# A change to a kernel

A Trainium2 kernel in raw Bass. Each change is traced through the code before it is run; then its result is given, and at the end why.

## The inputs

From the reference program:

~~~python
D_MODEL = 1024
BATCH = 1
SEQ = 256
DEPTH = 2
HEAD_DIM = 64
BRANCH_WIDTH = D_MODEL
N_BRANCH = 3
SSM_INNER = BRANCH_WIDTH
SSM_HEAD_DIM = 64
SSM_HEADS = SSM_INNER // SSM_HEAD_DIM
SSM_GROUPS = 4
SSM_HEADS_PER_GROUP = SSM_HEADS // SSM_GROUPS
SSM_STATE = 128
SSM_CONV_DIM = SSM_INNER + 2 * SSM_GROUPS * SSM_STATE
CONV_WIDTH = 4
SSD_CHUNK = 128
SWA_HEADS = BRANCH_WIDTH // HEAD_DIM
SWA_KV_HEADS = 4
SWA_GROUP = SWA_HEADS // SWA_KV_HEADS
SWA_WINDOW = 128
SWA_BLOCK = 128
FOX_HEADS = BRANCH_WIDTH // HEAD_DIM
FOX_BLOCK = 128
ROPE_THETA = 10000.0
NORM_EPS = 1e-6
IN_SIZES = (SSM_CONV_DIM, SSM_INNER, SSM_HEADS,
            SWA_HEADS * HEAD_DIM, SWA_KV_HEADS * HEAD_DIM, SWA_KV_HEADS * HEAD_DIM, BRANCH_WIDTH,
            FOX_HEADS * HEAD_DIM, FOX_HEADS * HEAD_DIM, FOX_HEADS * HEAD_DIM, FOX_HEADS, BRANCH_WIDTH,
            N_BRANCH * D_MODEL)
N_IN = sum(IN_SIZES)
DEPTH_2 = 1
MEM_LEN = 256
SSM_WIDTH = 512
SSM_GROUP = 16
SSM_STATE_2 = 64
def setup_inputs(seed=0):
    out = dict(first_inputs(seed))
    for name, value in second_inputs(seed + 1).items():
        if name != "x":
            out[name + "_2"] = value
    return out
def setup_inputs(seed=0):
    import zlib
    import numpy as np
    out = dict(_drawn_inputs(seed))
    spreads = {}
    factors = {'sinks': 3.731,
     'g_mem_2': 8.0,
     'lam_re_2': 64.0,
     'log_dt_2': 173.504,
     'c_im_2': 28.816,
     'g_q_2': 26.126,
     'g_k_2': 35.378,
     'g_qm_2': 6.594,
     'g_km_2': 7.961,
     'b_group_2': 52.976,
     'b_expert_2': 36.951,
     'lam_im_2': 8.0,
     'b_re_2': 8.0,
     'b_im_2': 8.0,
     'c_re_2': 8.0,
     'w_glu_2': 4.385,
     'g_ffn_2': 6.909}
    for name, (base, spread) in spreads.items():
        noise = np.random.default_rng([zlib.crc32(name.encode()), seed]).standard_normal(out[name].shape)
        drawn = base * np.exp(spread * noise) if base else spread * noise
        out[name] = __import__('jax').numpy.asarray(drawn.astype(out[name].dtype))
    for name, factor in factors.items():
        out[name] = (out[name] * factor).astype(out[name].dtype)
    return out
~~~

## The kernel

This version passes the check below. Parts that the changes do not touch are left out, as marked.

~~~python
from contextlib import ExitStack
from dataclasses import dataclass
import itertools
import numpy as np
import concourse.bass as bass
from concourse import mybir
F32 = mybir.dt.float32
F32R = mybir.dt.float32r
BF16 = mybir.dt.bfloat16
I32 = mybir.dt.int32
ALU = mybir.AluOpType
ACT = mybir.ActivationFunctionType
AX = mybir.AxisListType.X
ADD, SUB, MUL, MAX, MIN = ALU.add, ALU.subtract, ALU.mult, ALU.max, ALU.min
P = 128
D = 1024
S = 256
T = S // P
KD = D // P
# ... lines 20 to 23 left out
LATER, STRUCK = 1e37, -1e38
LAYERS = 2
AHEAD = 3
PK = 2
CH = 512
# ... lines 29 to 34 left out
HEADS, HD = 16, 64
# ... lines 36 to 41 left out
ST = SG * SN // P
TOPK = min(256, S // 4)
EXP, FF = 32, 512
# ... lines 45 to 52 left out
ROWS = [rows_for(r, skip) for r, skip in zip(BLOCK_RANK, BLOCK_SKIP)]
WAYS = [P // n for n in ROWS]
LOAD = [RANKS.index(r) for r in BLOCK_RANK]
SLOTS = 2 * S
SLOT_QUARTERS = SLOTS // 256
LAST_START = [SLOTS - n for n in ROWS]
SKIP = 1048576.0
MAMBA = [2, 2, 2, 2, 1] * 2 + [1, 3, 1, 1, 1] + [1] * 9 + [1, 1, 1]
WINDOW = [3, 1, 3, 1, 1, 1] + [1] * 18 + [1]
FORGET = [1, 1] + [1] * 18 + [1]
# ... lines 63 to 71 stand in the diff
    for _ in range(head):
        next(main)
    for share in shares:
        next(side)
# ... lines 76 to 81 left out
def run(steps):
    for _ in steps:
        pass
def braid(main, **sides):
    for side, pieces in BRAID:
# ... lines 87 to 99 left out
    def __call__(self, sem, by=1):
        self.n[sem.name] = self.n.get(sem.name, 0) + by
        return self.n[sem.name]
class Own:
    def __init__(self, engine, sem):
        self.engine, self.sem, self.n = engine, sem, {}
        self.last = None
    def did(self, inst, sem=None, value=None):
        sem = self.sem if sem is None else sem
        if value is None:
            value = self.n.get(sem.name, 0) + 1
        self.n[sem.name] = value
        inst.then_inc(sem, 1)
        self.last = (sem, value)
    def prev(self):
        sem, value = self.last
        self.engine.wait_ge(sem, value)
class Banks:
    def __init__(self, slots):
        self.slots, self.at = slots, 0
    def turn(self):
        self.at += 1
        return self.slots[(self.at - 1) % len(self.slots)]
# ... lines 123 to 155 left out
def build(nc, d, out):
    ctx = ExitStack()
    with ctx:
        starts = {}
        def sb(name, cols, dt=F32):
            starts[name] = -(-nc.sbuf_base // 32) * 32
            return ctx.enter_context(nc.sbuf_tensor(name, [P, cols], dt))
        def over_tile(name, cols, tile, skip=0, dt=F32R):
            return nc.alloc_sbuf_tensor_at(name, [P, cols], dt, offset=starts[tile] + 4 * skip)
        def sem(name):
            return ctx.enter_context(nc.semaphore(name))
# ... lines 167 to 176 left out
        full = [sem(f"full{i}") for i in range(8)]
        drained = [sem(f"drained{i}") for i in range(8)]
# ... lines 179 to 185 left out
        y_a_ready, rope_ready, lf_ready, merged_ready, rot_ready, sel_ready, y_dsa_done, heads_ready, v_ready, states_ready, gelu_ready, y_ssm_done = (
            sem(n) for n in ("y_a_ready", "rope_ready", "lf_ready", "merged_ready", "rot_ready", "sel_ready", "y_dsa_done", "heads_ready",
                             "v_ready", "states_ready", "gelu_ready", "y_ssm_done"))
# ... lines 189 to 195 stand in the diff
        router_ready, gained_made, token_factor, in_counting = (sem(n) for n in ("router_ready", "gained_made", "token_factor", "in_counting"))
        order_in, order_ready, in_blocks, silu_made, hid_done = (sem(n) for n in ("order_in", "order_ready", "in_blocks", "hidden_silu", "hid_done"))
        last_in, rows_cleared, ends_summed = (sem(n) for n in ("last_in", "rows_cleared", "ends_summed"))
# ... lines 199 to 205 left out
        merged = sb("merged", T * D)
        R = [sb(f"r{i}", T * D) for i in range(11)]
# ... lines 208 to 213 left out
        scratch = [sb(f"scratch{i}", CH) for i in range(4)]
# ... lines 215 to 217 left out
        pos_f = sb("positions", T + S)
        rows2 = sb("rows2", 64 * 2 + 128 * 2 + NGRP + EXP)
        selmask = sb("selected_mask", T * S, BF16)
        bank_all = ctx.enter_context(nc.psum_tensor("bank", [P, 8 * CH], F32))
# ... lines 222 to 234 left out
        h_flat, y_flat = (over_tile(n + "_all", KD * S, n + "_hi", 0, F32) for n in ("h", "y"))
        h_all, y_all = by_k(h_flat[:, :], KD), by_k(y_flat[:, :], KD)
        spare = [over_tile(f"spare{i}", T * D, f"w_hi{i}", 0, F32) for i in range(4)] + [over_tile(f"spare_{n}", T * D, n, 0, F32) for n in ("h_lo", "y_lo")]
# ... lines 238 to 283 left out
        def cols_of(tag, w, c0, n, dst3, dcol, kind="plain", scale=None, lhs=hT, whole=False):
            got = []
# ... lines 286 to 290 left out
        def mix_of(tag, y3, n_k, wg, wp, bias, first, lhs=None, **ready):
# ... lines 292 to 295 left out
            got = []
# ... lines 297 to 302 left out
        def out_of(tag, w, ready, whole=False, scale=None):
            yk = yT
            sp = split(tag, m3, yk, KD, ready)
            sp.by_columns = True
            sp.scale = scale
            return [Chunk((tag, i), yk, w[:, n0:n0 + CH], KD, CH, "residual", split=sp if i == 0 else None, needs=sp, whole=whole, three=whole,
                          dst=lambda t, n0=n0: x3[:, t, n0:n0 + CH]) for i, n0 in enumerate(range(0, D, CH))]
# ... lines 310 to 320 left out
        state = R[10][:, 0:D]
# ... lines 322 to 335 left out
        gates_half = [over_tile(f"gates_{n}", LAYERS * G, "merged", (i + 1) * P)[:, :] for i, n in enumerate(("hi", "lo"))]
# ... lines 337 to 359 left out
        kmv = tok(R[4][:, :])
# ... lines 361 to 364 left out
        qT_m, kT_m = by_k(R[8][:, 0:D], 4), by_k(R[8][:, D:2 * D], 4)
# ... lines 366 to 371 stand in the diff
        gained = tok(R[0][:, :])
        QUARTERS = [(half, t) for half in range(2) for t in range(T)]
        e2 = {}
        e2["kmv"] = cols_of("kmv", d["w_mem_kv"], 0, 2 * CH, kmv, 0, lhs=mem_pair)
        for c in e2["kmv"]:
# ... lines 377 to 384 left out
        def mix2(i, tag, y3, wup, lhs=None, first=False, **ready):
# ... lines 386 to 389 left out
            products = [Chunk(((tag, 2), "branch", n), yk, d[wup][:, n * CH:(n + 1) * CH], 4, CH, "branch", first=first, whole=True,
                              split=sp if n == 0 else None, needs=sp, dst=lambda t, n=n: m3[:, t, n * CH:(n + 1) * CH], gate=lambda t, n=n: place(n, t)) for n in range(2)]
            return gates, products
        u2, q2, kvi2, qm2 = (cols_of(n, w2, c0, c, dst, o, **of_h) for n, c0, c, dst, o in
                             (("u2", U2, CH, u3, 0), ("q2", Q2, CH, qk, 0), ("kvi", KVI2, QM2 - KVI2, qk, CH), ("qm", QM2, CH, qm3, 0)))
        (gates_d, products_d), (gates_m, products_m) = mix2(1, "dsa", y_dsa, "w_up_dsa", first=True, heads="dsa"), mix2(2, "mem", y_m, "w_up_mem", heads="mem")
# ... lines 396 to 403 stand in the diff
                pieces.append((c.src.rearrange("p (k n) -> p k n", k=KD), c.n, KD))
# ... lines 405 to 409 left out
        for l in range(LAYERS):
            for stage in ("first", "mamba", "window", "forget", "last"):
# ... lines 412 to 418 stand in the diff
                if c.three:
# ... lines 420 to 424 left out
        def step_of(x, kind, j):
            if kind == "down":
# ... lines 427 to 433 stand in the diff
        for x in range(BLOCKS):
# ... lines 435 to 438 left out
        xs = by_k(over_tile("xs", KD * SLOTS, "r4", 0, F32)[:, :], KD)
# ... lines 440 to 448 left out
        last_by_token = scratch[1][:, :].rearrange("p (w t d s) -> p w t d s", w=2, t=T, d=2)
# ... lines 450 to 456 stand in the diff
        slots = over_tile("slots", T * SLOTS, "scratch0")[:, :].rearrange("p (t s) -> p t s", t=T)
# ... lines 458 to 465 left out
        both = chosen_bf[:, :].rearrange("p (c e) -> p c e", c=2)
# ... lines 467 to 470 left out
        start_f, before, beyond = (bias_rows[1][:, 248 + 38 * i:248 + 38 * i + BLOCKS] for i in range(3))
# ... lines 472 to 492 left out
        acc, used_at, last_pv = {}, {}, {}
# ... lines 494 to 503 left out
        def tensor_program(e):
            nx = Awaited()
            bulk, bulk2, ssm_banks, work, mixed = Banks([0, 1, 2, 3]), Banks([0, 1]), Banks([2, 3]), Banks([4, 5, 6]), Banks([7])
            score_banks, turn_bank = Banks([4, 5]), Banks([6])
            n_piece, n_used, n_bias = [0], [0], [0]
            def take(ring, key):
                b = ring.turn()
                uses[b] += 1
                if uses[b] > 1:
                    e.wait_ge(drained[b], uses[b] - 1)
                acc[key] = (b, uses[b])
                return b, banks[b]
            def await_drained(key):
                b, n = acc[key]
                e.wait_ge(drained[b], n)
# ... lines 519 to 565 left out
            def dense(chunks):
                for c in chunks:
# ... lines 568 to 581 left out
                    if c.whole:
                        mine = []
                        for i in range(T * c.n_k // PK):
# ... lines 585 to 599 left out
                            if k0 + PK == c.n_k:
                                done.then_inc(full[b], 1)
# ... lines 602 to 607 left out
                    got = [take(bulk, (c.name, t)) for t in range(T)]
# ... lines 609 to 615 left out
                    for k0 in range(0, c.n_k, c.pk):
# ... lines 617 to 622 left out
                        for t, (b, bank) in enumerate(got):
# ... lines 624 to 627 left out
                            if ends:
                                done.then_inc(full[b], 1)
                        if ends:
                            used_at[n] = (full[got[1][0]], acc[(c.name, 1)][1])
# ... lines 632 to 645 stand in the diff
                        for j in range(2):
                            last[j].then_inc(full[got[j][0]], 1)
                    if 1 <= i <= len(units):
                        t, h0 = units[i - 1]
                        n = 2 * keys_of(t) // P
                        for j in range(2):
                            await_drained(("sc", tag, i - 1, j))
                        p = p_buf[(i - 1) % 2]
                        b, bank = take(turn_bank, ("pt", tag, i - 1))
                        for j in range(n):
                            done = e.transpose(bank[:, j * P:(j + 1) * P], p[:, j * P:(j + 1) * P], ident)
                        done.then_inc(full[b], 1)
                    if i >= 2:
                        t, h0 = units[i - 2]
                        kb = keys_of(t) // P
                        await_drained(("pt", tag, i - 2))
                        pT = pT_buf[i % 2]
                        for j in range(2):
                            h = h0 + j
                            g = (t, h // per_bank)
                            if g not in filled:
                                filled[g] = 0
                                take(mixed, ("pv", tag) + g)
                                last_pv[tag] = g
                            b, n = acc[("pv", tag) + g]
                            c = (h % per_bank) * dv
                            for kk in range(kb):
                                done = e.matmul(banks[b][:, c:c + dv], pT[:, (j * kb + kk) * P:(j * kb + kk + 1) * P], v_of(h, kk),
                                                start=(kk == 0), stop=(kk == kb - 1))
                            filled[g] += 1
                            if filled[g] == per_bank:
                                done.then_inc(full[b], 1)
                    yield
            def mamba(l):
                for half in range(2):
                    await_drained((((f"xbc{half}", l), 1), 1))
                    transposes(("raw", l, half), blocks_of(xbc[half], KD))
                    if half == 0:
# ... lines 684 to 687 left out
                        done.then_inc(full[b], 1)
# ... lines 689 to 737 left out
            def window(l):
# ... lines 739 to 747 left out
                def products(h, t, dst, alone):
                    keys, par = (t + 1) * P, HD * (h % 2)
# ... lines 750 to 756 left out
            def forget(l):
# ... lines 758 to 772 left out
                def products(h, t, dst, alone):
                    keys, par = (t + 1) * P, HD * (h % 2)
# ... lines 775 to 789 left out
            def first(l):
# ... lines 791 to 813 left out
            def sparse():
# ... lines 815 to 819 left out
                for t in range(T):
                    for par in range(2):
# ... lines 822 to 825 left out
                        done.then_inc(full[b], 1)
                    yield
                e.wait_ge(sel_ready, T)
                def products(h, t, dst, alone):
                    par = 64 * (h % 2)
# ... lines 831 to 835 left out
            def memory():
# ... lines 837 to 839 left out
                transposes(("kTm",), blocks_of(kmv[:, :, 0:CH], 4))
                yield
                await_drained(("kTm", 1))
# ... lines 843 to 849 stand in the diff
                await_drained(("uT", 1))
                def inputs(u):
                    k, j2 = divmod(u, 2)
                    e.wait_ge(in_b[k % 2], 32 * (k // 2 + 1))
                    for w in range(2):
                        b, bank = take(ssm_banks, ("bu", k, j2, w))
                        for j in range(2):
                            done = e.matmul(bank[:, j * S:(j + 1) * S], quarter_mats(k)[w][:, 2 * j2 + j, :], uT[:, k, :], start=True, stop=True)
                        done.then_inc(full[b], 1)
                def outputs(k):
                    e.wait_ge(states_ready, k + 1)
# ... lines 861 to 866 left out
                    done.then_inc(full[b], 1)
# ... lines 868 to 880 left out
                for k in range(0, 4, 2):
# ... lines 882 to 885 left out
                    done.then_inc(full[b], 1)
                yield
            def turn_quarter(q):
                half, t = QUARTERS[q]
                await_drained((("out2", half), t))
# ... lines 891 to 912 left out
            def moe():
# ... lines 914 to 984 left out
                for i in range(4):
                    await_drained(("xs", 0, i))
                for x in range(BLOCKS):
# ... lines 988 to 998 left out
                    if x == 3:
# ... lines 1000 to 1005 left out
                        done.then_inc(full[b], 1)
                turn_hidden(BLOCKS - 1)
                await_drained(("last",))
# ... lines 1009 to 1020 left out
                for t in range(T):
                    for n in range(2):
                        weighted(1, t, n, banks[acc[("end", t, n)][0]]).then_inc(ends_summed, 1)
            for l in range(LAYERS):
# ... lines 1025 to 1030 left out
                if l < LAYERS - 1:
                    weave(dense(L[l]["last"]), next_norm(l + 1), n_pieces(L[l]["last"]), NEXT)
                else:
                    weave(dense(L[l]["last"]), prepare(), n_pieces(L[l]["last"]), PREPARE)
            e.wait_ge(mem_lo, 4)
            run(dense(e2["kmv"]))
# ... lines 1037 to 1044 stand in the diff
        def vector_program(v):
            nx = Awaited()
            o = Own(v, own_dve)
            n_silu = [0]
            def await_full(key):
                b, n = acc[key]
                v.wait_ge(full[b], n)
                return b, n, banks[b]
            def await_drained(key):
                b, n = acc[key]
                v.wait_ge(drained[b], n)
            def tt(out_, a, b, op, sem=None, value=None):
                o.did(v.tensor_tensor(out_, a, b, op), sem, value)
            def ts(out_, a, s1, s2, op0, op1=None, sem=None, value=None):
                o.did(v.tensor_scalar(out_, a, s1, s2, op0) if op1 is None else v.tensor_scalar(out_, a, s1, s2, op0, op1), sem, value)
            def stt(out_, a, s1, b, op0, op1, sem=None, value=None):
                o.did(v.scalar_tensor_tensor(out_, a, s1, b, op0, op1), sem, value)
# ... lines 1062 to 1085 left out
            def split_half(s, half):
                for j in range(T):
# ... lines 1088 to 1091 left out
                    tt(by_k(scratch[2 + j][:, :], 4), by_k(bank[:, :], 4), bc(small_cols[:, s.col0 + 4 * half:s.col0 + 4 * half + 4], P), MUL, drained[b], n)
# ... lines 1093 to 1178 left out
            def dense(chunks):
                for c in chunks:
                    if c.split is not None:
                        do_split(c.split)
                    for k0 in range(0, c.n_k, c.pk):
                        feed(n_piece[0] + AHEAD)
                        n_piece[0] += 1
                        if c.whole and 2 * (k0 + c.pk) == c.n_k:
                            evict(c, [0])
                        if k0 + c.pk == c.n_k:
                            evict(c, [1] if c.whole else range(T))
                        yield
# ... lines 1191 to 1327 left out
            def attention(tag, units, heads, dv, keys_of, y3, stats_of, sink=None, gated=False):
                mx_all, sum_all = stats_of
                per_bank = min(CH // dv, heads)
                filled = {}
                for i in range(len(units) + 2):
                    if i < len(units):
                        t, h0 = units[i]
                        for j in range(2):
                            await_full(("sc", tag, i, j))
                        c = t * heads + h0
                        mx = mx_all[:, c:c + 2]
                        two = bank_all[:, 4 * CH:6 * CH].rearrange("p (h k) -> p h k", h=2)
                        o.did(v.tensor_reduce(mx, two[:, :, 0:keys_of(t)], AX, MAX))
                        o.prev()
                        if sink is not None:
                            tt(mx, mx, sink[:, h0:h0 + 2], MAX)
                            o.prev()
                        ts(mx, mx, -1.0, None, MUL, sem=max_made)
                    if i >= 2:
                        t, h0 = units[i - 2]
                        for j in range(2):
                            g = (t, (h0 + j) // per_bank)
                            filled[g] = filled.get(g, 0) + 1
                            if filled[g] == per_bank:
                                first = g[1] * per_bank
                                finish(tag, g, t, first, i - 2, heads, dv, per_bank, y3, mx_all, sum_all, sink, gated)
                    yield
            def finish(tag, g, t, h0, unit, heads, dv, nh, y3, mx_all, sum_all, sink, gated):
# ... lines 1356 to 1364 left out
                else:
                    for j in range(2):
                        await_drained(("sc", tag, unit, j))
# ... lines 1368 to 1374 left out
                if gated:
# ... lines 1376 to 1378 left out
                    tt(dst, dst, bank[:, 0:nh * dv], MUL, drained[b], n)
                else:
                    b, n, bank = await_full(("pv", tag) + g)
                    tt(d3, bank[:, 0:nh * dv].rearrange("p (h c) -> p h c", h=nh), bc(sm, dv), MUL, drained[b], n)
# ... lines 1383 to 1476 left out
            def turns():
                first = by_k(R[8][:, 0:512], 2 * ST)
# ... lines 1479 to 1488 left out
                tt(first[:, ST:2 * ST, :], steps, bc(thn, 16), MUL)
                o.prev()
                tt(first[:, 0:ST, :], steps, bc(tht, 16), MUL)
                o.prev()
                ts(whole, first, ROUND, None, ADD)
                o.prev()
# ... lines 1495 to 1500 stand in the diff
                    part = slice(4 * i, 4 * i + 4)
                    tt(turn[:, i * D:(i + 1) * D].rearrange("p (s a b) -> p s a b", s=4, a=16), a16[:, part, :].unsqueeze(3).to_broadcast([P, 4, 16, 16]),
                       b1[:, part, :].unsqueeze(2).to_broadcast([P, 4, 16, 16]), ADD)
                o.prev()
# ... lines 1505 to 1515 stand in the diff
                await_drained((("q2", 0), 1))
                await_drained((("kvi", 0), 1))
                def heads(x3_, n):
                    return x3_[:, :, 0:HD * n].rearrange("p t (h c) -> p t h c", c=HD)
                ss, r, tmp = head_stats
                x9 = heads(qk, 9)
# ... lines 1522 to 1546 left out
                o.did(v.tensor_copy(rot[:, :, 576:640], rot[:, :, 512:576]))
                o.did(v.tensor_copy(rot[:, :, 960:1024], rot[:, :, 896:960]), rot_ready)
# ... lines 1549 to 1584 stand in the diff
                yield from attention("dsa", UNITS_DSA, 8, HD, lambda t: S, y_dsa, att["dsa"])
            def memory():
                ts(g_qm, g_qm, 128 ** -0.5, None, MUL)
                o.prev()
                await_drained((("kmv", 1), 1))
# ... lines 1590 to 1592 left out
                def heads(x3_):
# ... lines 1594 to 1611 left out
            def ssm():
# ... lines 1613 to 1616 left out
                def unit(u):
# ... lines 1618 to 1624 left out
                    (b0, n0, bank0), (b1, n1, bank1) = await_full(("bu", k, j2, 0)), await_full(("bu", k, j2, 1))
# ... lines 1626 to 1633 left out
                    tt(tm, bre, es, MUL, drained[b0], n0)
# ... lines 1635 to 1868 left out
            def moe():
# ... lines 1870 to 1884 left out
                for x in range(BLOCKS + 1):
# ... lines 1886 to 1898 left out
                    if x == 4:
                        b, n, bank = await_full(("last",))
# ... lines 1901 to 1913 left out
            def first(l):
# ... lines 1915 to 1947 left out
            for t in range(T):
                stt(x3[:, t, :], x3[:, t, :], r[:, t:t + 1], R[9][:, 0:D], MUL, MUL, scaled_made)
            feed(n_piece[0] + AHEAD + 2)
# ... lines 1951 to 1963 stand in the diff
        def scalar_program(a):
# ... lines 1965 to 1968 left out
            def await_full(key):
                b, n = acc[key]
                a.wait_ge(full[b], n)
                return b, banks[b]
            def await_drained(key):
                b, n = acc[key]
                a.wait_ge(drained[b], n)
            def feed(upto):
                while n_fed[0] <= min(upto, len(pieces) - 1):
# ... lines 1978 to 1986 left out
                    if n == first_late + 3:
                        b, k = acc[((("ssm", 2), "branch", 1), T - 1)]
                        a.wait_ge(full[b], k)
                    a.copy(halves(n)[0], raw_of(n)).then_inc(w_hi, 1)
            def rsqrt(r, x):
# ... lines 1992 to 1994 left out
                a.activation(r, r, ACT.Exp, scale=-0.5).then_inc(heads_guess, 1)
# ... lines 1996 to 2005 left out
            def split_half(s, half):
                for j in range(T):
                    await_drained(("split", s.tag, 2 * half + j))
                    a.copy(s.pair[0][:, 4 * half:4 * half + 4, j * P:(j + 1) * P], by_k(scratch[2 + j][:, :], 4)).then_inc(half_made, 1)
# ... lines 2010 to 2071 left out
            def dense(chunks):
                for c in chunks:
                    if c.split is not None:
                        do_split(c.split)
                    for k0 in range(0, c.n_k, c.pk):
                        feed(n_piece[0] + AHEAD)
                        n_piece[0] += 1
                        if c.whole and 2 * (k0 + c.pk) == c.n_k:
                            evict(c, [0])
                        if k0 + c.pk == c.n_k:
                            evict(c, [1] if c.whole else range(T))
                        yield
# ... lines 2084 to 2138 left out
            def attention(tag, units, heads, dv, keys_of, p_buf, pT_buf, stats_of, sink=False):
                mx_all, sum_all = stats_of
                per_bank = min(CH // dv, heads)
                filled = {}
                for i in range(len(units) + 2):
                    if i < len(units):
                        t, h0 = units[i]
                        keys, c = keys_of(t), t * heads + h0
                        a.wait_ge(max_made, nx(max_made))
                        for j in range(2):
                            b, bank = await_full(("sc", tag, i, j))
                            a.activation(p_buf[i % 2][:, j * keys:(j + 1) * keys], bank[:, 0:keys], ACT.Exp,
                                         bias=mx_all[:, c + j:c + j + 1], accum_out=sum_all[:, c + j:c + j + 1]).then_inc(drained[b], 1)
                    if 1 <= i <= len(units):
                        n = 2 * keys_of(units[i - 1][0])
                        b, bank = await_full(("pt", tag, i - 1))
                        a.copy(pT_buf[(i - 1) % 2][:, 0:n], bank[:, 0:n]).then_inc(drained[b], 1)
                    if i >= 2 and sink:
                        t, h0 = units[i - 2]
                        for j in range(2):
                            g = (t, (h0 + j) // per_bank)
                            filled[g] = filled.get(g, 0) + 1
                            if filled[g] == per_bank:
                                c = t * heads + g[1] * per_bank
                                a.wait_ge(sink_sum, nx(sink_sum))
                                a.activation(es_b[:, c:c + per_bank], es_b[:, c:c + per_bank], ACT.Exp).then_inc(sink_exp, 1)
                    yield
# ... lines 2166 to 2209 left out
            def table(half):
                sine, cosine = R[2 + half][:, :], R[half][:, :]
                a.wait_ge(turns_made, 2 * half + 2)
                a.activation(cosine, sine, ACT.Abs).then_inc(turned_abs, 1)
                a.wait_ge(turned_abs, half + 1)
                a.activation(cosine, cosine, ACT.Sin, bias=quarter_turn, scale=-2 * PI).then_inc(table_made, 1)
                a.activation(sine, sine, ACT.Sin, scale=2 * PI).then_inc(table_made, 1)
                yield
            def sparse():
                rsqrt(*head_stats[1::-1])
# ... lines 2220 to 2227 stand in the diff
                yield
                copy_blocks(("qTm",), qT_m, 4)
                copy_blocks(("kTm",), kT_m, 4)
                yield
                yield from attention("mem", UNITS_MEM, 4, 128, lambda t: S, p_9, pT_9, att["mem"])
            def ssm():
# ... lines 2234 to 2238 left out
                a.activation(g1, g1, ACT.Tanh, scale=0.5 * 2.0 * (2.0 / np.pi) ** 0.5).then_inc(gelu_tanh, 1)
                yield
                for k in (0, 2):
                    b, bank = await_full(("glu", k))
                    a.activation(g1[:, k * S:(k + 2) * S], bank[:, :], ACT.Tanh, scale=0.5).then_inc(drained[b], 1)
# ... lines 2244 to 2247 left out
            def fill(q, i):
                b, bank = await_full(("xs", q, i))
                a.copy(xs[:, 2 * i:2 * i + 2, q * 256:(q + 1) * 256], by_k(bank[:, :], 2)).then_inc(drained[b], 1)
# ... lines 2251 to 2273 left out
            def square_quarter(q):
                half, t = QUARTERS[q]
                await_drained((("out2", half), t))
# ... lines 2277 to 2311 left out
            def first(l):
# ... lines 2313 to 2326 left out
                if l == 0:
                    a.wait_ge(in_gates, 16 * LAYERS)
# ... lines 2329 to 2346 left out
            await_drained(((("out", LAYERS - 1), 1), 1))
# ... lines 2348 to 2353 left out
            run(dense(e2["kmv"]))
            run(table(0))
# ... lines 2356 to 2362 stand in the diff
        def pool_program(g):
# ... lines 2364 to 2370 left out
            def store_gates():
# ... lines 2372 to 2375 left out
                g.wait_ge(gates_stored, 48 * LAYERS)
# ... lines 2377 to 2385 left out
            def scale_quarter(k):
                c0, c1 = quarter_mats(k)[2:4]
# ... lines 2388 to 2393 stand in the diff
                g.tensor_tensor(c0, c0, f_r, MUL)
# ... lines 2395 to 2401 left out
            def braided():
                g.wait_ge(bias_used, sum(c.bias is not None for e in L for c in e["forget"] + e["last"]))
                for k in range(4):
                    scale_quarter(k)
            def store_rows(x):
# ... lines 2407 to 2412 left out
                g.indirect_dma_start(d["y_rows"].rearrange("r (w c) -> (r w) c", w=ways), bass.IndirectOffsetOnAxis(ap=row_i[:, x:x + 1], axis=0),
                                     y_out[x % 2][:, 0:D // ways], None, bounds_check=2 * S * ways - 1, oob_is_err=False).then_inc(scattered[x % 2], 16)
            def moe():
                norm_root()
                for x in range(last_blocks[0]):
# ... lines 2418 to 2426 stand in the diff
                    g.wait_ge(scattered[i], 16 * ((last_blocks[0] + 1 - i) // 2))
                for t in range(T):
                    for c in range(2):
                        g.indirect_dma_start(own_rows[t][c], None, d["y_rows"][:, :],
                                             bass.IndirectOffsetOnAxis(ap=position_i[:, c * T + t:c * T + t + 1], axis=0),
                                             bounds_check=SLOTS - 1, oob_is_err=False).then_inc(in_y[t], 16)
# ... lines 2433 to 2448 left out
        def sync_program(s):
# ... lines 2450 to 2459 left out
            def dense(chunks):
                for c in chunks:
                    for k0 in range(0, c.n_k, c.pk):
                        feed(n_piece[0] + AHEAD + 2)
                        n_piece[0] += 1
                        yield
            def load_rows(l):
# ... lines 2467 to 2470 left out
                s.dma_start(rows[:, 0:80], d["rows"][:, r0:r0 + 80].to_broadcast([P, 80])).then_inc(in_rows, 16)
# ... lines 2472 to 2488 left out
            def ssm():
                yield
                for u in range(8):
                    if u in (1, 3):
                        for w in range(2):
                            b, n = acc[("bu", u // 2, 1, w)]
                            s.wait_ge(full[b], n)
                        load_b(u // 2 + 2)
                    if u in (3, 5):
                        b, n = acc[("ys", (u - 3) // 2)]
                        s.wait_ge(full[b], n)
                        load_c((u - 3) // 2 + 2)
                    if u == 6:
                        s.wait_ge(states_ready, 2)
# ... lines 2503 to 2528 left out
            s.dma_start(rows2[:, :], d["rows"][:, r0:r0 + n_small].to_broadcast([P, n_small])).then_inc(in_rows2, 16)
            b, n = acc[("memT", 3)]
            s.wait_ge(full[b], n)
            s.dma_start(R[9][:, 0:D], d["rows"][:, ROWS2["final"]:ROWS2["final"] + D].to_broadcast([P, D])).then_inc(in_final, 16)
            run(dense(e2["kmv"]))
            for k in range(2):
                load_b(k)
# ... lines 2536 to 2542 stand in the diff
                wr = R[1][:, 0:KD * n_r].rearrange("p (k n) -> p k n", k=KD)
                s.dma_start(wr[:, :, 0:NGRP], d["w_group"].rearrange("(k p) n -> p k n", p=P)).then_inc(in_router, 16)
                s.dma_start(wr[:, :, NGRP:n_r], d["w_expert"].rearrange("(k p) n -> p k n", p=P)).then_inc(in_router, 16)
                s.dma_start(gain_row, d["rows"][:, ROWS2["ffn"]:ROWS2["ffn"] + D].to_broadcast([P, D])).then_inc(in_gain, 16)
# ... lines 2547 to 2551 left out
                s.wait_ge(full[b], n)
# ... lines 2553 to 2555 left out
            for i in range(EXP):
                x = LOAD.index(i)
                expert = s.value_load(expert_i[0:1, x:x + 1], min_val=0, max_val=EXP - 1)
                for n, kind in enumerate(("gate", "up", "down")):
                    source = d["w_" + kind][bass.DynSlice(expert, 1)].rearrange("e (p k) n -> p (e k n)", p=P)
                    for j in range(2):
# ... lines 2562 to 2567 stand in the diff
                    s.wait_ge(x_final, t * 2 + n + 1)
                    s.dma_start(out[t * P:(t + 1) * P, n * CH:(n + 1) * CH], x3[:, t, n * CH:(n + 1) * CH]).then_inc(stored, 16)
            s.wait_ge(stored, 32 * T)
def shape_constants():
    i = np.arange(P)
    c = np.zeros((P, 1280 + CH + 6 * BLOCKS), np.float32)
# ... lines 2574 to 2596 left out
    for j, table in enumerate((i[:, None] % np.array(ROWS), i[:, None] // np.array(ROWS), np.array(WAYS)[None, :])):
        c[:, 1280 + CH + (3 + j) * BLOCKS:1280 + CH + (4 + j) * BLOCKS] = table
    return c
def kernel(**inputs):
# ... lines 2601 to 2659 left out
    d["y_rows"] = nc.dram_tensor("y_rows", (2 * S, D), F32, kind="Internal").ap()
# ... lines 2661 to 2664 left out
~~~

## The check

Each version is built for the chip and then run in the instruction-level simulator with its race detector on. The run must end, and the outputs must be finite and agree with the reference within bounds. A version can fail by a data race, a semaphore race, a deadlock, NaN or inf, wrong values, a read of memory that it has not written, or a refusal by the build. The simulator fills memory that was never written with NaN and refuses most reads of bytes that still belong to an earlier tile. The race detector takes semaphore waits and drains, with what follows from them, as order. Queue order serves between TensorE's matmuls and transposes, except in the row-tile case below; on another engine it does not order a compute instruction's write after an earlier compute instruction's read, whatever the distance. It also counts as data races, when nothing orders them, two engines on one PSUM bank and 32-partition quadrant, reads included; two matmuls from different row tiles of one tiling mode into one bank and quadrant; and two Pool instructions in which different Q7 cores both read or both write the same 16 partitions, the cores being counted from each operand's start partition. A wait on an engine's compute instruction covers its earlier compute instructions. Most reads of SBUF or PSUM bytes last written under another tensor's name are refused, padding included.

## Change 1, to the kernel above

~~~diff
--- before.py
+++ after.py
@@ -63,9 +63,9 @@
 PREPARE = [3, 3, 6, 12]
 FIRST, NEXT = [1, 4, 4], [22, 2]
 BRIDGE = [6, 3, 2, 1]
-BRAID = [("S", 3), ("S", 3), ("S", 2), ("S", 0), ("C", 5), ("C", 0), ("S", 1), ("C", 4), ("C", 6), ("S", 1), ("C", 0), ("C", 1), ("C", 0),
+BRAID = [("S", 3), ("S", 3), ("S", 2), ("S", 0), ("C", 5), ("C", 0), ("S", 1), ("C", 0), ("C", 7), ("S", 1), ("C", 1), ("C", 1), ("C", 0),
          ("S", 2), ("C", 0), ("C", 1), ("M", 2), ("C", 0), ("C", 1), ("S", 2), ("C", 0), ("C", 1), ("C", 0), ("M", 1), ("S", 1),
-         ("M", 1), ("M", 1), ("M", 0), ("M", 1), ("S", 0), ("M", 0), ("M", 0), ("S", 0)]
+         ("M", 1), ("S", 0), ("M", 1), ("M", 1), ("M", 1), ("S", 0), ("M", 1), ("M", 0)]
 UNITS, UNITS_DSA, UNITS_MEM = ([(t, h) for t in range(T) for h in range(0, n, 2)] for n in (HEADS, 8, 4))
 def weave(main, side, n_main, shares, head=1):
     total, due, given = sum(shares), 0, head
@@ -189,7 +189,7 @@
         heads_var, heads_guess = sem("heads_var"), sem("heads_guess")
         turns_made, turned_abs, table_made = sem("turns_made"), sem("turned_abs"), sem("table_made")
         quarter_scaled, quarter_used, x_final = sem("quarter_scaled"), sem("quarter_used"), sem("x_final")
-        in_moe = [sem(f"in_moe{i}") for i in range(15)]
+        in_moe = [sem(f"in_moe{i}") for i in range(17)]
         m_used = sem("m_used")
         mem_hi, mem_lo = sem("mem_hi_made"), sem("mem_lo_made")
         in_gain, ht_hi_made, ht_lo_made, mask_ready, slots_ready = (sem(n) for n in ("in_gain", "ht_hi_made", "ht_lo_made", "mask_ready", "slots_ready"))
@@ -366,6 +366,8 @@
         uT, ysT = by_k(spare[0][:, 0:D], 4), by_k(spare[0][:, D:2 * D], 4)
         v_at = [(spare[i][:, 0:D], spare[i][:, D:2 * D]) for i in (1, 2)]
         grown = [by_k(spare[3][:, i * D:(i + 1) * D], 4) for i in range(2)]
+        valid, later = ([y_flat[:, (2 * i + t) * S:(2 * i + t + 1) * S] for t in range(T)] for i in range(2))
+        weighed = [merged[:, t * D:(t + 1) * D] for t in range(T)]
         side_tmp, gelu_tmp = y_flat[:, D:2 * D], spare[1][:, 0:D]
         def quarter_mats(k):
             return [spare[5 - k % 2][:, j * CH:(j + 1) * CH].rearrange("p (i c) -> p i c", i=4) for j in range(4)]
@@ -396,8 +398,8 @@
         gates_s, products_s = mix2(0, "ssm", None, "w_up_ssm", lhs=(ysT,))
         e2["u"] = u2
         e2["side"] = q2 + kvi2 + qm2 + gates_s + gates_d + gates_m + products_d
-        e2["memory"] = products_m
-        e2["last"] = products_s + out_of("out2", d["w_out_2"], (merged_ready, 8 * LAYERS + 8), whole=True, scale=0.5)
+        e2["state"] = products_s
+        e2["last"] = products_m + out_of("out2", d["w_out_2"], (merged_ready, 8 * LAYERS + 8), whole=True, scale=0.5)
         pieces = []
         def add_pieces(c):
             if c.pk == KD:
@@ -412,7 +414,7 @@
                 for c in L[l][stage]:
                     add_pieces(c)
         in_halves = list(range(len(pieces)))
-        for stage in ("kmv", "u", "side", "memory", "last"):
+        for stage in ("kmv", "u", "side", "state", "last"):
             for c in e2[stage]:
                 at_piece = len(pieces)
                 add_pieces(c)
@@ -427,7 +429,7 @@
                 return first_step(x + 1) + (4 if x + 1 < BLOCKS else 0) + j
             return first_step(x) + 2 * ("gate", "up").index(kind) + j
         PLACES = ([R[i][:, :] for i in range(7, 11)] + [spare[i][:, :] for i in (1, 2, 3, 5, 4)] + [w_raw[:, i * 2 * D:(i + 1) * 2 * D] for i in range(3)]
-                  + [spare[0][:, :], y_flat[:, :], h_flat[:, :]])
+                  + [spare[0][:, :], y_flat[:, :], h_flat[:, :], R[6][:, :], R[3][:, :]])
         def load_of(x, kind, j):
             return 6 * LOAD[x] + 2 * ("gate", "up", "down").index(kind) + j
         last_use = {}
@@ -450,7 +452,9 @@
         of_last, of_second = (scratch[3][:, i * P:(i + 1) * P].rearrange("p (t s) -> p t s", t=T) for i in range(2))
         last_mask = scratch[3][:, 2 * P:3 * P].rearrange("p (w s) -> p w s", w=2)
         last_weights = scratch[0][:, :].rearrange("p (w t s) -> p w t s", w=2, t=T)
-        own_rows = [[R[i][:, 0:D], R[i][:, D:2 * D]] for i in (3, 6)]
+        last_scattered = 6 * (EXP - 2)
+        own_rows = [[PLACES[q % len(PLACES)][:, 0:D], PLACES[q % len(PLACES)][:, D:2 * D]] for q in (last_scattered - 2, last_scattered - 1)]
+        zeros = scratch[3][:, 3 * P:4 * P]
         def by_parts(x, bank):
             return bank.rearrange("p (k h s) -> p k s h", k=4, h=WAYS[x])
         y_out = [merged[:, i * D:(i + 1) * D] for i in range(2)]
@@ -632,14 +636,14 @@
                         else:
                             used(n, done)
                         yield
-            def attention(tag, units, heads, dv, keys_of, products, rest, v_of, p_buf, pT_buf):
+            def attention(tag, units, heads, dv, keys_of, products, rest, v_of, p_buf, pT_buf, ring=score_banks):
                 per_bank = min(CH // dv, heads)
                 filled = {}
                 for i in range(len(units) + 2):
                     if i < len(units):
                         t, h0 = units[i]
                         keys = keys_of(t)
-                        got = [take(score_banks, ("sc", tag, i, j)) for j in range(2)]
+                        got = [take(ring, ("sc", tag, i, j)) for j in range(2)]
                         last = [products(h0 + j, t, got[j][1][:, 0:keys], not rest) for j in range(2)]
                         for added in rest:
                             last = [added(h0 + j, t, got[j][1][:, 0:keys]) for j in range(2)]
@@ -843,7 +847,7 @@
                 def products(h, t, dst, alone):
                     return e.matmul(dst, qT_m[:, h, t * P:(t + 1) * P], kT_m[:, h, :], start=True, stop=alone)
                 yield from attention("mem", UNITS_MEM, 4, 128, lambda t: S, products, (), lambda h, b: kmv[:, b, CH + h * 128:CH + (h + 1) * 128],
-                                     [R[9][:, 0:CH], R[9][:, CH:2 * CH]], [R[9][:, 2 * CH:3 * CH], R[9][:, 3 * CH:4 * CH]])
+                                     [R[9][:, 0:CH], R[9][:, CH:2 * CH]], [R[9][:, 2 * CH:3 * CH], R[9][:, 3 * CH:4 * CH]], Banks([4, 5, 2, 3]))
             def ssm():
                 await_drained((("u2", 0), 1))
                 transposes(("uT",), blocks_of(u3, 4))
@@ -1037,8 +1041,8 @@
             norm_split(e2["h"])
             run(dense(e2["u"]))
             braid(dense(e2["side"]), S=ssm(), C=sparse(), M=memory())
-            run(dense(e2["memory"]))
             e.wait_ge(y_ssm_done, 1)
+            run(dense(e2["state"]))
             weave(dense(e2["last"]), bridge(), n_pieces(e2["last"]), BRIDGE)
             moe()
         @block.vector
@@ -1495,6 +1499,9 @@
                 stt(first, whole, ROUND, first, SUB, SUB)
                 o.prev()
             def table(half):
+                table_sums(half)
+                table_turns(half)
+            def table_sums(half):
                 a16, b1 = (by_k(R[8][:, 0:512], 2 * ST)[:, i * ST + 8 * half:i * ST + 8 * half + 8, :] for i in range(2))
                 turn, whole = (R[i + half][:, :] for i in (2, 0))
                 for i in range(2):
@@ -1505,11 +1512,19 @@
                 for i in range(2):
                     ts(whole[:, i * D:(i + 1) * D], turn[:, i * D:(i + 1) * D], ROUND, None, ADD)
                 o.prev()
+            def table_turns(half):
+                turn, whole = (R[i + half][:, :] for i in (2, 0))
                 for i in range(2):
                     cols = slice(i * D, (i + 1) * D)
                     stt(turn[:, cols], whole[:, cols], ROUND, turn[:, cols], SUB, SUB, turns_made)
             def by_h(a, h):
                 return a.rearrange("p (h c) -> p h c", h=h)
+            def causal():
+                for t in range(T):
+                    ts(valid[t], pos_f[:, T:T + S], pos_f[:, t:t + 1], None, ALU.is_le)
+                o.prev()
+                for t in range(T):
+                    ts(later[t], valid[t], -1.0, LATER, ADD, MUL)
             def sparse():
                 v.wait_ge(in_rows2, 16)
                 ts(g_q, g_q, HD ** -0.5, None, MUL)
@@ -1549,36 +1564,24 @@
                 yield
                 yield
                 for t in range(T):
-                    isc, valid, tmp_i = R[9][:, 0:S], R[9][:, S:2 * S], R[9][:, 2 * S:3 * S]
+                    isc = R[9][:, 0:S]
                     wi, top = wi_all[:, 4 * t:4 * t + 4], top8[:, 8 * t:8 * t + 8]
                     ts(wi, qk[:, t, 960:964], 4 ** -0.5 * HD ** -0.5, None, MUL)
-                    o.prev()
-                    first = True
+                    so_far = later[t]
                     for par in range(2):
-                        b, n, bank = await_full(("isc", t, par))
+                        await_drained(("isc", t, par))
                         for j in range(2):
                             h = 2 * j + par
-                            ts(isc if first else tmp_i, bank[:, j * S:(j + 1) * S], 0.0, wi[:, h:h + 1], MAX, MUL, *((drained[b], n) if j else ()))
                             o.prev()
-                            if not first:
-                                tt(isc, isc, tmp_i, ADD)
-                                o.prev()
-                            first = False
-                    ts(valid, pos_f[:, T:T + S], pos_f[:, t:t + 1], None, ALU.is_le)
-                    o.prev()
-                    ts(tmp_i, valid, -1.0, LATER, ADD, MUL)
-                    tt(isc, isc, valid, MUL)
-                    o.prev()
-                    tt(isc, isc, tmp_i, ADD)
+                            stt(isc, weighed[t][:, h * S:(h + 1) * S], wi[:, h:h + 1], so_far, MUL, ADD)
+                            so_far = isc
                     o.prev()
                     for _ in range(TOPK // 8):
                         o.did(v.max(top, isc))
                         o.prev()
                         o.did(v.match_replace(isc, top, isc, STRUCK))
                         o.prev()
-                    ts(isc, isc, STRUCK, None, ALU.is_equal)
-                    o.prev()
-                    tt(isc, isc, valid, MUL)
+                    stt(isc, isc, STRUCK, valid[t], ALU.is_equal, MUL)
                     o.prev()
                     ts(selmask[:, t * S:(t + 1) * S], isc, -1.0, -NEG, ADD, MUL, sel_ready)
                     yield
@@ -1951,13 +1954,15 @@
             normalize(x3, normed2)
             feed(n_piece[0] + AHEAD + 4)
             turns()
-            table(0)
+            table_sums(0)
             run(dense(e2["kmv"]))
             do_split(e2["h"])
+            table_turns(0)
             table(1)
             run(dense(e2["u"]))
+            causal()
             braid(dense(e2["side"]), S=ssm(), C=sparse(), M=memory())
-            run(dense(e2["memory"]))
+            run(dense(e2["state"]))
             weave(dense(e2["last"]), bridge(), n_pieces(e2["last"]), BRIDGE)
             moe()
         @block.scalar
@@ -2220,8 +2225,11 @@
                 yield
                 copy_blocks(("aT",), aT, KD)
                 yield
-                yield
-                yield
+                for t in range(T):
+                    for par in range(2):
+                        b, bank = await_full(("isc", t, par))
+                        a.activation(weighed[t].rearrange("p (j u c) -> p u j c", j=2, u=2)[:, par], bank[:, :].rearrange("p (j c) -> p j c", j=2), ACT.Relu).then_inc(drained[b], 1)
+                    yield
                 yield from attention("dsa", UNITS_DSA, 8, HD, lambda t: S, p_9, pT_9, att["dsa"])
             def memory():
                 rsqrt(*mem_stats[1::-1])
@@ -2356,7 +2364,7 @@
             do_split(e2["h"])
             weave(dense(e2["u"]), table(1), n_pieces(e2["u"]), [2], 2)
             braid(dense(e2["side"]), S=ssm(), C=sparse(), M=memory())
-            run(dense(e2["memory"]))
+            run(dense(e2["state"]))
             weave(dense(e2["last"]), bridge(), n_pieces(e2["last"]), BRIDGE)
             moe()
         @block.gpsimd
@@ -2388,6 +2396,8 @@
                 tmc = [r[:, :].rearrange("p (i c) -> p i c", i=4) for r in bias_rows]
                 f_r, f_i = (bc(x[:, 4 * k:4 * k + 4], P) for x in (fr5, fi5))
                 g.wait_ge(in_c[k % 2], 32 * (k // 2 + 1))
+                if k == 2:
+                    g.wait_ge(states_ready, 3)
                 g.tensor_tensor(tmc[0], c0, f_i, MUL)
                 o.did(g.tensor_tensor(tmc[1], c1, f_i, MUL))
                 o.prev()
@@ -2418,9 +2428,9 @@
                     store_rows(x)
                     if x == 0:
                         g.wait_ge(scattered[0], 16)
-                        o.did(g.memset(own_rows[0][0][0:P // 2, :], 0.0))
+                        o.did(g.memset(zeros, 0.0))
                         o.prev()
-                        g.dma_start(d["y_rows"][LAST_START[-1]:SLOTS, :], own_rows[0][0][0:P // 2, :]).then_inc(rows_cleared, 16)
+                        g.dma_start(d["y_rows"][LAST_START[-1]:SLOTS, :].rearrange("r (a f c) -> (r a) f c", a=2, f=4), zeros.unsqueeze(1).to_broadcast([P, 4, P])).then_inc(rows_cleared, 16)
                         g.wait_ge(rows_cleared, 16)
                 g.wait_ge(own_rows_ready, 1)
                 for i in range(2):
@@ -2536,7 +2546,7 @@
                 load_c(k)
             run(dense(e2["u"]))
             braid(dense(e2["side"]), S=ssm(), C=idle(14), M=idle(8))
-            run(dense(e2["memory"]))
+            run(dense(e2["state"]))
             def bridge():
                 s.wait_ge(states_ready, 4)
                 n_r = NGRP + EXP
@@ -2562,6 +2572,9 @@
                         q = 6 * i + 2 * n + j
                         if q >= len(PLACES):
                             s.wait_ge(m_used, last_use[q - len(PLACES)] + 1)
+                        if q == len(PLACES) - 1:
+                            b, k = acc[("xs", SLOT_QUARTERS - 1, 3)]
+                            s.wait_ge(full[b], k)
                         s.dma_start(PLACES[q % len(PLACES)], source[:, j * 2 * D:(j + 1) * 2 * D]).then_inc(in_moe[q % len(PLACES)], 16)
             for t in range(T):
                 for n in range(2):
~~~

### Trace

1. Hunks in order.
   - BRAID: other shares for side pieces.
   - `in_moe`: 17 semaphores instead of 15.
   - `valid`/`later` in `y_flat`, `weighed` in `merged`.
   - `e2`: "state" = products_s, "last" = products_m + out2.
   - `PLACES` gains `R[6]` and `R[3]`.
   - `own_rows` are taken from `PLACES`; `zeros` is the tail of `scratch[3]`.
   - TensorE attention gains `ring`; memory passes `Banks([4, 5, 2, 3])`.
   - VectorE: `table` is split in two, `causal` is new, `sparse` scoring is rewritten.
   - ScalarE: a Relu evicts the `isc` banks into `weighed`.
   - Pool: a wait on `states_ready` and a new clear DMA.
   - SP: a wait before the first load into the last place.

2. BRAID counts. New shares: first line 3+3+2+0+5+0+1+0+7+1+1+1+0 = 24, second line 11, third line 0+1+1+1+1+1+0 with S shares 0 = 5, total 40. Old: 26 + 11 + 3 = 40. C entries are 14 in both, matching `idle(14)`; M entries are 2 + 6 = 8, matching `idle(8)`; S entries stay at 11. Memory attention has 4 + 2 = 6 steps, so with two leading steps it fills the six M entries of the third line. All C entries lie before those, so `p_9` is not shared by two live attentions. The totals balance.

3. `valid` and `later`. `valid` takes columns 0..511 of `y_flat`, `later` 512..1023, and `side_tmp` starts at 1024: disjoint. In `causal`, both `valid` writes precede `o.prev()`, and a wait covers earlier instructions, so the `later` writes read finished data. The readers in `sparse` follow several `o.prev()`. The dsa split may reuse these bytes, but it follows the selection. No overlap is found in the printed lines.

4. `weighed`. The Relu output is `"p (j u c) -> p u j c"` with j=2, u=2, c=256, indexed by `par`: column block 2j+par, which is h. The input is 512 columns as (j c). Shapes agree, and the reader uses `weighed[t][:, h*S:(h+1)*S]`. VectorE waits with `await_drained(("isc", t, par))`, and ScalarE increments `drained[b]` in that Relu. The name read is `merged`, the name written. `m3` is only accumulated by products_d afterwards, which needs y_dsa. It holds.

5. The values in `sparse`. `later` is 0 or -1e37. The first `stt` gives weight·relu + later, and the rest accumulate. A masked position is -1e37 in fp32 since the scores vanish beside it, as before. `stt(isc, isc, STRUCK, valid[t], is_equal, MUL)` equals the old pair. For t=1 the first write of `isc` follows `ts(wi...)` and `o.prev()`, which covers the selmask read. Equivalent.

6. Memory attention banks on TensorE. UNITS_MEM = (0,0), (0,2), (1,0), (1,2). `take(ring, ...)` with ring 4,5,2,3 gives:
   - unit 0: banks 4, 5
   - unit 1: banks 2, 3
   - unit 2: banks 4, 5
   - unit 3: banks 2, 3

   ScalarE looks its bank up: `b, bank = await_full(("sc", tag, i, j))`, so it follows. VectorE does wait by key, `await_full(("sc", tag, i, j))`, but then reads `two = bank_all[:, 4 * CH:6 * CH]`. Is this line altered in the diff? No hunk touches it. It is fixed on banks 4 and 5.

7. Unit 1 by hand. VectorE waits for full[2] and full[3], then reduces banks 4 and 5, which hold unit 0's scores. ScalarE's unit 0 `a.activation(p_buf..., bank[:, 0:keys], ACT.Exp` reads banks 4 and 5 after `max_made` of unit 0. Does anything order that Exp against VectorE's second reduce? TensorE at i=1 takes banks 2 and 3, whose earlier users are ssm tiles, and issues unit 1's scores before `await_drained(("sc", tag, i - 1, j))`. So full[2] and full[3] for unit 1 carry no news of the unit 0 Exp. VectorE itself only knows that it issued `max_made`. The pair is unordered on one bank and the same quadrants. The Trainium skill's PSUM page says ScalarE and VectorE on one bank × quadrant collide even when both read.

8. Unit 2 as well. TensorE takes bank 4 with `e.wait_ge(drained[b], uses[b] - 1)`, which is the unit 0 Exp of ScalarE. VectorE's misplaced reduce for unit 1 increments no drain of banks 4 or 5. In the attention code, before issuing unit 2's scores TensorE has passed the unit 0 drains and the `pt` transposes of unit 0. So its matmul into bank 4 may meet VectorE's unit 1 read. By the attention code alone this would be a second unordered pair, TensorE write against VectorE read.

9. Could the values still be right? The maximum is only a shift, used in both the exponent and the sum, so a wrong but similar maximum cancels. Wrong values are thus uncertain, while the missing order is fixed by the code. The VectorE body of `memory` after its head statistics is left out. ScalarE's `memory` waits `max_made` through `attention("mem", ...)`, and in the printed VectorE lines `max_made` is produced in the `attention` with the fixed banks, so its use for "mem" is the natural reading.

10. Bank sharing of 2 and 3 with ssm. The `glu` tiles and memory scores both go through `take`, with `uses[b]` and `drained[b]` kept per bank. Issue order on TensorE sets the counts, so no cycle is visible.

11. Pool's wait. `if k == 2: g.wait_ge(states_ready, 3)`: state 3 comes from `bu` of quarter 2, which needs `load_b(2)` and outputs of quarter 0, not the scaled matrices of quarter 2. No cycle is seen.

12. `own_rows`. last_scattered = 6·30 = 180; places 178 mod 17 = 8 and 179 mod 17 = 9, i.e. `spare[4]` and the first `w_raw` third, distinct. The gathers wait `own_rows_ready`, whose producer is left out. The clear: 64 rows × 1024 = 65536 elements; `(r a)` = 128, f·c = 512, and the source is [128, 4, 128]. Counts match. `zeros` is columns 384..511 of `scratch[3]`, past `last_mask`.

13. `R[3]` is place 16. SP waits for the last `xs` tile before q = 16; `R[6]` is place 15 and has no such wait. Its last reader is in left-out lines, so nothing is concluded.

14. Weighing. Step 7 is met in memory attention of the second part, before any MoE work, and holds whatever the timing, since order is judged by semaphores. Step 8 is the same fault seen from TensorE. Wrong values would only be a later effect. The forecast is a PSUM bank race between VectorE's fixed read of banks 4 and 5 and ScalarE's Exp or TensorE's next scores.

Verdict before the run: it fails with a data race (chance of passing: 8 in 100).

### Result

The version failed with a data race.

~~~text
PsumBankConflict: PSUM bank conflict (core 0): DVE READ(bank) and the earlier PE WRITE(bank) both use PSUM bank 4, partitions 0-31, and nothing orders them: the earlier instruction is PE instruction #4980 and engine DVE is only synchronized with PE instructions through #4972.
Prior Instruction I-6337 :  PE Matmult out=[dt.float32@bank_set+2432:[[4096, 128], [1, 128]]] in=[dt.float32@consts_set:[[1280, 128], [1, 128]], dt.float32@r10_set+384:[[2048, 128], [1, 128]]] start_tensor_calc=True stop_tensor_calc=True is_transpose=True tile_size=(128, 128) tile_position=(0, 0)  update:S[full4]++1
Current Instruction I-11517 : DVE TensorReduce wait:S[full3]>=43 out=[dt.float32@small_set+648:[[1888, 128], [1, 2]]] in=[dt.float32@bank_set+2048:[[4096, 128], [512, 2], [1, 256]]] op=AluOpType.max axis=AxisListType.X  update:S[dve]++1
~~~

## Trying a fix

Steps 6 and 8 found it: `two` stays on banks 4 and 5. Here `full3` >= 43 admits the DVE TensorReduce through PE #4972, unit 1's score; PE #4980, a transpose from `r10`, had reused bank 4. The read must follow the unit's own first bank, looked up in `acc`.

~~~diff
--- before.py
+++ after.py
@@ -1341,5 +1341,6 @@
                         c = t * heads + h0
                         mx = mx_all[:, c:c + 2]
-                        two = bank_all[:, 4 * CH:6 * CH].rearrange("p (h k) -> p h k", h=2)
+                        low = acc[("sc", tag, i, 0)][0]
+                        two = bank_all[:, low * CH:(low + 2) * CH].rearrange("p (h k) -> p h k", h=2)
                         o.did(v.tensor_reduce(mx, two[:, :, 0:keys_of(t)], AX, MAX))
                         o.prev()
~~~

Every unit takes two banks, so the pairs are 4, 5 and 2, 3, adjacent and in order. The reduce then reads the banks it awaited, and the Exp that drains them waits for `max_made`, so no later take can overtake the read. Other attentions still resolve to 4 and 5. What remains is a fault that this one hid: the new BRAID order, the added places or the left-out users of `merged` and `R[3]`. Chance of passing: 80 in 100.

The patched version passed the check.

The run confirms that the reduce now reads the pair it awaited; the patched version was not run on a chip. It is a cure: no wait is added, and the four-bank ring and the rest of the change stay. "unit 1's score" is an inference, since the message does not name the unit. "Other attentions still resolve to 4 and 5" rests partly on left-out users of the ring. The slice still assumes adjacent, ascending pairs.

## Why change 1 failed

The check counts two engines on one PSUM bank and quadrant as a race unless something orders them. Before the change every unit's scores lay in banks 4 and 5, so the `drained` count of the unit's Exp, which itself waits for `max_made`, kept the next take of those banks behind the reduce.

On a chip, the Trainium skill's PSUM page gives `PSUM_COLLISION` and wrong data to readers for such an overlap. Apart from timing, the maximum would come from another tile; how far the softmax would be off was not run.

The trace in hindsight. The forecast of a PSUM bank race was right. Step 6 decided it, by setting the unchanged `4 * CH:6 * CH` against units 1 and 3 on banks 2 and 3.

Step 14 missed the reported pair with "ScalarE's Exp or TensorE's next scores": the message names a TensorE transpose out of `r10_set`. The pairs of steps 7 and 8 were argued from the attention code alone. No run reported them, and the braided steps between the units, which are partly left out, may order them. Step 8 also takes unit 0's Exp to be the drain that unit 2 awaits on bank 4, without allowing for other tiles there. The patched version has neither pair, because the reduce follows its bank.

Step 9 rested on left-out lines for VectorE's "mem" call; the TensorReduce waiting on `full3` settles that. Step 10 guessed that the `glu` tiles share banks 2 and 3; the lines that take them are not printed. Step 4 lets `m3` be "only accumulated" by `products_d`; that chunk list is made with `first=True`, which marks it as the one that starts the sum, and adding to what lies there would take in the scores of `weighed`. The eviction that uses `first` is left out. Step 3's remark on the dsa split and step 13's doubt about `R[6]` also rest on left-out lines; the pass removes the latter for the checker only.

To carry over. When a PSUM tile's ring of banks changes, look in every engine's program for reads and writes that name the bank by a fixed column range instead of by the tile's key; waiting on the right `full` semaphore covers TensorE's earlier instructions, and does not keep its later writes out of another bank.
